# A change to a kernel

A Trainium2 kernel in Tile. Each change is traced through the code before it is run; then its result is given, and at the end why.

## The inputs

From the reference program:

~~~python
D_MODEL = 1024
BATCH = 1
SEQ = 1024
DEPTH = 2
CTX_LEN = 256
GRID_W = 64
HEAD_DIM = 64
NA_HEADS = 6
NA_WIN_ROWS = 8
NA_WIN_COLS = 16
GLA_HEADS = 4
GLA_DK = 32
GLA_DV = 64
GLA_RANK = 16
GLA_GATE_NORM = 16.0
GLA_CHUNK = 64
GQA_Q_HEADS = 6
GQA_KV_HEADS = 2
GQA_REP = GQA_Q_HEADS // GQA_KV_HEADS
Q_BLOCK = 128
ROPE_THETA = 10000.0
ROPE_AXIS_PAIRS = HEAD_DIM // 4
FFN_HIDDEN = ((8 * D_MODEL + 3 * 256 - 1) // (3 * 256)) * 256
NA_W = NA_HEADS * HEAD_DIM
GLA_KW = GLA_HEADS * GLA_DK
GLA_VW = GLA_HEADS * GLA_DV
GQA_QW = GQA_Q_HEADS * HEAD_DIM
GQA_KVW = GQA_KV_HEADS * HEAD_DIM
MIX_W = NA_W + GLA_VW + GQA_QW
IN_WIDTHS = (NA_W, NA_W, NA_W, GLA_KW, GLA_KW, GLA_VW, GLA_VW, 2 * GLA_RANK, GQA_QW, GQA_KVW, GQA_KVW)
IN_COLS = sum(IN_WIDTHS)
IN_SPLITS = [int(s) for s in np.cumsum(IN_WIDTHS)[:-1]]
DEEPNORM_ALPHA = (2.0 * DEPTH) ** 0.25
DEEPNORM_BETA = (8.0 * DEPTH) ** -0.25
LN_EPS = 1e-5
RMS_EPS = 1e-6
kernel_name = 'hybrid_na_gla_gqa_dit_block'
def setup_inputs(seed: int = 0) -> dict:
    key = jax.random.key(seed)
    ks = jax.random.split(key, 20)
    def nrm(k, shape, scale):
        return jax.random.normal(k, shape, jnp.float32) * scale
    L = DEPTH
    return {
        'x': nrm(ks[0], (BATCH, SEQ, D_MODEL), 1.0),
        'c': nrm(ks[1], (BATCH, D_MODEL), 1.0),
        'ctx': nrm(ks[2], (BATCH, CTX_LEN, D_MODEL), 1.0),
        'c_ctx': nrm(ks[3], (D_MODEL,), 1.0),
        'w_ada': nrm(ks[4], (L, D_MODEL, 6 * D_MODEL), 0.5 * D_MODEL ** -0.5),
        'b_ada': nrm(ks[5], (L, 6 * D_MODEL), 0.02),
        'w_in': nrm(ks[6], (L, D_MODEL, IN_COLS), D_MODEL ** -0.5),
        'na_rpb': nrm(ks[7], (L, NA_HEADS, 2 * NA_WIN_ROWS - 1, 2 * NA_WIN_COLS - 1), 0.1),
        'gla_wa2': nrm(ks[8], (L, 2, GLA_RANK, GLA_KW), GLA_RANK ** -0.5),
        'gla_ba': nrm(ks[9], (L, 2, GLA_KW), 0.02),
        'gla_norm_w': 1.0 + nrm(ks[10], (L, GLA_DV), 0.05),
        'gqa_qnorm_w': 1.0 + nrm(ks[11], (L, HEAD_DIM), 0.05),
        'gqa_knorm_w': 1.0 + nrm(ks[12], (L, HEAD_DIM), 0.05),
        'w_out': nrm(ks[13], (L, MIX_W, D_MODEL), DEEPNORM_BETA * MIX_W ** -0.5),
        'ln1_g': 1.0 + nrm(ks[14], (L, D_MODEL), 0.05),
        'ln1_b': nrm(ks[15], (L, D_MODEL), 0.02),
        'w_ffn_in': nrm(ks[16], (L, D_MODEL, 2 * FFN_HIDDEN), D_MODEL ** -0.5),
        'w_ffn_out': nrm(ks[17], (L, FFN_HIDDEN, D_MODEL), DEEPNORM_BETA * FFN_HIDDEN ** -0.5),
        'ln2_g': 1.0 + nrm(ks[18], (L, D_MODEL), 0.05),
        'ln2_b': nrm(ks[19], (L, D_MODEL), 0.02),
    }
def setup_inputs(seed=0):
    import zlib
    import numpy as np
    out = dict(_drawn_inputs(seed))
    spreads = {}
    factors = {'ctx': 6.248,
     'c_ctx': 3.201,
     'b_ada': 5.595,
     'na_rpb': 64.0,
     'gla_wa2': 7.341,
     'gla_ba': 35.387,
     'gla_norm_w': 8.0,
     'gqa_qnorm_w': 8.0,
     'gqa_knorm_w': 8.0}
    for name, (base, spread) in spreads.items():
        noise = np.random.default_rng([zlib.crc32(name.encode()), seed]).standard_normal(out[name].shape)
        drawn = base * np.exp(spread * noise) if base else spread * noise
        out[name] = jnp.asarray(drawn.astype(out[name].dtype))
    for name, factor in factors.items():
        out[name] = (out[name] * factor).astype(out[name].dtype)
    return out
~~~

## The kernel

This version passes the check below. Parts that the changes do not touch are left out, as marked.

~~~python
from contextlib import ExitStack
import concourse.bass as bass
import concourse.tile as tile
from concourse import mybir
from concourse._compat import with_exitstack
F32 = mybir.dt.float32
F32R = mybir.dt.float32r
U32 = mybir.dt.uint32
I32 = mybir.dt.int32
AF = mybir.ActivationFunctionType
ALU = mybir.AluOpType
AX = mybir.AxisListType
PSUM = bass.MemoryType.PSUM
NOSYNC = mybir.DependencyInfo(mybir.DependencyClass.NoSync, mybir.DependencyReason.DATA)
DRAM = bass.MemoryType.DRAM
P = 128
NL = 2
D = 1024
KT = 8
SEQ = 1024
CTX = 256
NT = SEQ + CTX
FF = 2816
NFF = FF // P
ALPHA = (2.0 * NL) ** 0.25
LN_EPS = 1e-5
RMS_EPS = 1e-6
NEG = -3.0e38
FULL = ((0, 512), (512, 512), (1024, 256))
LAT = ((0, 512), (512, 512))
HCH = (2, 2, 3, 3, 3, 3, 3, 3)
NSLOT = 31
LEAD = 2
LN_LO = 3
AFF1, AFF2, AFF3 = "p", "p", "a"
LNC = (512, 512, 512, 512)
GROUPS = ((LAT[0:1], LAT[1:2], ((1024, 256),)), (LAT[0:1], LAT[1:2]))
GROUPS2 = ((LAT[0:1], LAT[1:2], ((1024, 256),)), (LAT[0:1], LAT[1:2]))
AHEAD = 3
LOADAT = 3
SIDE0 = 3
STEPS = (2, 1)
UORD = ((0, 4, 1, 5, 2, 6, 3, 7, 8, 9),) * 2
NPH = (7, 8)
NFIRST = 3
TPOS = 0
CYLD = 2
ADAC = 1
PT5 = 5
KBP = 9
HPOOL = 6
ORD = (0, 1, 2, 3, 4, 5, 6, 7, 8, 9, 10, 11)
SPLITS = {6: (3,), 7: (4,), 8: (0, 1), 9: (2,), 10: (5,), 11: (6,)}
V_BADA, V_L1G, V_L1B, V_L2G, V_L2B, V_BA, V_GN, V_QN, V_KN, NV = 0, 48, 56, 64, 72, 80, 82, 83, 84, 85
C_ID, C_ROT, C_BLK, C_DIAG, C_HEAD, NC_ = 0, 128, 256, 320, 384, 386
@with_exitstack
def body(ctx: ExitStack, tc, xT, cT, w_ada, w_in, nbias, wa2, w_out, w_fi, w_fo, vecs, cc, consts, ropes, gmask, out):
    nc = tc.nc
    act, dve, pool, pe = nc.scalar, nc.vector, nc.gpsimd, nc.tensor
    const = ctx.enter_context(tc.tile_pool(name="const", bufs=1))
    slots = ctx.enter_context(tc.tile_pool(name="slots", bufs=NSLOT))
    wp = ctx.enter_context(tc.tile_pool(name="wp", bufs=2))
    tmp = ctx.enter_context(tc.tile_pool(name="tmp", bufs=4))
    small = ctx.enter_context(tc.tile_pool(name="small", bufs=4))
    mod_p = ctx.enter_context(tc.tile_pool(name="modp", bufs=1))
    ps_p = ctx.enter_context(tc.tile_pool(name="ps_p", bufs=2, space=PSUM))
    ps_q = ctx.enter_context(tc.tile_pool(name="ps_q", bufs=2, space=PSUM))
    ps_x = ctx.enter_context(tc.tile_pool(name="ps_x", bufs=2, space=PSUM))
    ps_a = ctx.enter_context(tc.tile_pool(name="ps_a", bufs=2, space=PSUM))
    spool = ctx.enter_context(tc.tile_pool(name="spool", bufs=3))
    apool = ctx.enter_context(tc.tile_pool(name="apool", bufs=2))
    dram = ctx.enter_context(tc.tile_pool(name="dram", bufs=1, space=DRAM))
    D1 = D4 = nc.scalar; D3 = nc.sync; D2 = D5 = nc.sync
    D6 = D7 = D8 = D9 = D10 = nc.sync
    def slot(dt=F32, name="sl"):
        return slots.tile([P, NT], dt, tag="s", name=name)
    def t512(name="t5"):
        return tmp.tile([P, 512], F32, tag="t5", name=name)
    def bank_p(name):
        return ps_p.tile([P, 512], F32, tag="p", name=name)
    def bank_q(name):
        return ps_q.tile([P, 512], F32, tag="q", name=name)
    def bank_x(name):
        return ps_x.tile([P, 512], F32, tag="x", name=name)
    def bank_a(name):
        return ps_a.tile([P, 512], F32, tag="a", name=name)
    def f(ap):
        return ap.bitcast(F32)
    cst = const.tile([P, NC_], F32, name="cst")
# ... lines 90 to 93 left out
    gmf = const.tile([P, 6, 64], F32, name="gm")
    nc.sync.dma_start(gmf, gmask)
    gm = gmf.bitcast(U32)
    ones = const.tile([P, 32], F32, name="ones")
    dve.memset(ones, 1.0)
    onesm = const.tile([P, P], F32, name="onesm")
    dve.memset(onesm, 1.0 / (32.0 * D))
    one1 = const.tile([P, 1], F32, name="one1")
    dve.memset(one1, 1.0)
    ccr = const.tile([P, KT, 2], F32, name="ccr")
    nc.sync.dma_start(ccr, cc)
    scc = const.tile([P, KT, 32], F32, name="scc")
    dve.memset(scc, 0.0)
    act.activation(scc[:, :, 0:2], ccr, AF.Silu)
    vec = [const.tile([P, NV], F32, name=f"vec{l}") for l in range(NL)]
    for l in range(NL):
        nc.sync.dma_start(vec[l], vecs[l])
    kn8 = [const.tile([P, 1], F32, name=f"kn8{l}") for l in range(NL)]
    for l in range(NL):
        dve.tensor_scalar(kn8[l], vec[l][:, V_KN:V_KN + 1], 0.125, None, ALU.mult)
    mod = [mod_p.tile([P, 6, KT, 2], F32, name=f"mod{l}") for l in range(NL)]
    adasel = const.tile([P, 2, 2], F32, name="adasel")
    quads = ident.rearrange("p (q b) -> p q b", b=32)
    dve.tensor_tensor(out=adasel, in0=quads[:, 0:4:2, 0:2], in1=quads[:, 1:4:2, 0:2], op=ALU.add)
    def ada_mm(ps, i, k, raw):
        q = 2 * i + k % 2
        pe.matmul(ps[32 * q:32 * q + 32, :], lhsT=scc[:, k, :], rhs=raw, start=(k < 2), stop=(k >= KT - 2))
    def ada_end(l, streams, ps, sel):
        sb = t512("adasb")
        act.copy(sb, ps)
        pv = bank_x("adav")
        for m in range(4):
            pe.matmul(pv[:, 4 * m:4 * m + 4], lhsT=sb[:, m * P:(m + 1) * P], rhs=sel, start=True, stop=True)
        for i, (part, half) in enumerate(streams):
            c0 = V_BADA + part * KT + half * 4
            dve.tensor_tensor(
                out=mod[l][:, part, half * 4:half * 4 + 4, :],
                in0=pv[:, 0:16].rearrange("p (m s) -> p m s", s=4)[:, :, 2 * i:2 * i + 2],
                in1=vec[l][:, c0:c0 + 4].unsqueeze(2).to_broadcast([P, 4, 2]), op=ALU.add)
    def ada_now(l, streams):
        ps = bank_p("adaps")
        for k in range(0, KT, 2):
            for i, (part, half) in enumerate(streams):
                col = part * D + half * 512
                raw = slot(F32, "adaw2")[:, :1024].rearrange("p (a b) -> p a b", a=2)
                nc.sync.dma_start(raw, w_ada[l, k * P:(k + 2) * P, col:col + 512].rearrange("(k p) f -> p k f", p=P))
                for j in range(2):
                    ada_mm(ps, i, k + j, raw[:, j])
        ada_end(l, streams, ps, adasel)
    ada_todo, ada_run, ada_st = [], [], {}
    def ada_later(l, parts):
        for part in parts:
            st = ((part, 0), (part, 1))
            ada_todo.extend((l, st, i, k) for k in range(KT) for i in range(2)) if l == 0 else \
                ada_todo.extend((l, st, i, k) for i in range(2) for k in range(KT))
    def ada_step(l, st, i, k, raw):
        if i == k == 0:
            ada_st["ps"] = bank_p("adaps") if l == 0 else None
        if l == 0:
            ada_mm(ada_st["ps"], i, k, raw)
            if i == 1 and k == KT - 1:
                ada_end(l, st, ada_st["ps"], adasel)
            return
        if k == 0:
            ada_st["acc"] = [spool.tile([P, 512], F32, tag="hl", name="adacc") for _ in range(2)]
        for s_, a in enumerate(ada_st["acc"]):
            if k == 0:
                dve.tensor_scalar(a, raw, scc[:, k, s_:s_ + 1], None, ALU.mult)
            else:
                dve.scalar_tensor_tensor(out=a, in0=raw, scalar=scc[:, k, s_:s_ + 1], in1=a, op0=ALU.mult, op1=ALU.add)
        if k == KT - 1:
            if i == 0:
                ada_st["ps"] = bank_a("adaps")
            for s_, a in enumerate(ada_st["acc"]):
                q = 2 * i + s_
                pe.matmul(ada_st["ps"][32 * q:32 * q + 32, :], lhsT=ones[:, 0:32], rhs=a, start=True, stop=True)
            if i == 1:
                ada_end(l, st, ada_st["ps"], ident[:, 0:P:32])
    def ada_tick(n):
        for t in ada_run:
            ada_step(*t)
        ada_run.clear()
        for _ in range(n):
            if ada_todo:
                l, st, i, k = ada_todo.pop(0)
                col = st[i][0] * D + st[i][1] * 512
                raw = apool.tile([P, 512], F32, tag="ada", name="adaw")
                gate(nc.sync.dma_start(raw, w_ada[l, k * P:(k + 1) * P, col:col + 512]), ada_st.get("after"))
                ada_run.append((l, st, i, k, raw))
    def ada_flush():
        while ada_todo or ada_run:
            ada_tick(2)
    mvec = {}
    def modvec(l, which, gcol=None, bcol=None, gl=None):
        A = mod_p.tile([P, KT, 2], F32, name=f"mA{l}{which}")
        B = mod_p.tile([P, KT, 2], F32, name=f"mB{l}{which}")
# ... lines 190 to 201 left out
    def split(dst_hi, dst_lo, src):
        act.copy(dst_hi, src)
        dve.tensor_tensor(out=dst_lo, in0=src, in1=f(dst_hi), op=ALU.subtract)
    def modulate(uh, ul, src, kt, l, which, t0, n, lo_eng):
        A, B = mvec[l, which]
        s = 0 if t0 < SEQ else 1
        u = t512("ut")
        dve.tensor_scalar(u[:, :n], src, A[:, kt, s:s + 1], B[:, kt, s:s + 1], ALU.mult, ALU.add)
        act.copy(uh[kt][:, t0:t0 + n], u[:, :n])
        lo_eng.tensor_tensor(out=ul[kt][:, t0:t0 + n], in0=u[:, :n], in1=f(uh[kt][:, t0:t0 + n]), op=ALU.subtract)
    def wunit(src, nk, cols, spare=False):
        raw = wp.tile([P, 1024], F32, tag="raw", name="wraw", bufs=2)
        if spare:
            hi, lo = slot(F32R, "whi2"), slot(F32R, "wlo2")
        else:
            hi = wp.tile([P, 1024], F32R, tag="whi", name="whi")
            lo = wp.tile([P, 1024], F32R, tag="wlo", name="wlo")
# ... lines 219 to 226 left out
    def w4(tag, name):
        return wp.tile([P, 1024], F32, tag=tag, name=name)
    def mm3(ps, wh, wl, xh, xl, t0, n, c0, cn, permuted=False, ks=None):
        nk = len(xh)
        o = ps[:cn, :n]
        if permuted and t0 < SEQ:
            def pick(t):
                return t[:, 0:SEQ].rearrange("p (r g c) -> p g r c", g=8, r=16)[:, t0 // P:(t0 + n) // P]
            o = o.rearrange("p (g r c) -> p g r c", r=16, c=8)
        else:
            def pick(t):
                return t[:, t0:t0 + n]
        for k in ks or range(nk):
            a, b = wh[:, k, c0:c0 + cn], wl[:, k, c0:c0 + cn]
            r, q = pick(xh[k]), pick(xl[k])
            pe.matmul(o, lhsT=a, rhs=r, start=(k == 0), stop=False)
            pe.matmul(o, lhsT=a, rhs=q, start=False, stop=False)
            ins = pe.matmul(o, lhsT=b, rhs=r, start=False, stop=(k == nk - 1))
        ada_st["after"] = ins
        return ins
    pace = {"n": 0, "every": 1, "steps": 2, "w": 0, "lo": 0}
    def dense(src, xh, xl, tcs, evac, cols=P, permuted=False):
        wh, wl = wunit(src, len(xh), cols)
        products(wh, wl, xh, xl, tcs, evac, cols, permuted)
    def dense_by_group(units, xh, xl, groups):
        ws = [wunit(src, len(xh), cols, i >= 2) for i, (src, _, cols, _) in enumerate(units)]
        for tcs in groups:
            for (wh, wl), (_, evac, cols, until) in zip(ws, units):
                products(wh, wl, xh, xl, [t for t in tcs if t[0] < until], evac, cols, False)
    def run(g):
        for _ in g:
            pass
    def products(*args):
        run(products_g(*args))
    def dense_g(src, xh, xl, tcs, evac, cols=P, permuted=False):
        wh, wl = wunit(src, len(xh), cols)
        yield from products_g(wh, wl, xh, xl, tcs, evac, cols, permuted)
    def products_g(wh, wl, xh, xl, tcs, evac, cols, permuted):
        for c0 in range(0, cols, P):
            cn = min(P, cols - c0)
            for (t0, n) in tcs:
                pace["n"] += 1
                if pace["n"] % pace["every"] == 0:
                    ada_tick(pace["steps"])
                ps = (bank_p, bank_q)[pace["n"] % 2]("mmps")
                mm3(ps, wh, wl, xh, xl, t0, n, c0, cn, permuted)
                evac(ps, t0, n, c0 // P)
                yield
    def rsqrt_cols(src, n, eps, rows=P):
        v = small.tile([P, 20], F32, tag="rq_v", name="rq_v", bufs=2)
        y = small.tile([P, 20], F32, tag="rq_y", name="rq_y", bufs=2)
        t = small.tile([P, 20], F32, tag="rq_t", name="rq_t", bufs=2)
        v, y, t = v[:rows, :n], y[:rows, :n], t[:rows, :n]
        dve.tensor_scalar(v, src, eps, None, ALU.add)
        dve.tensor_scalar(y.bitcast(I32), v.bitcast(I32), -0.5, 1597463007.0, ALU.mult, ALU.add)
        for _ in range(3):
            dve.tensor_tensor(out=t, in0=y, in1=y, op=ALU.mult)
            dve.scalar_tensor_tensor(out=t, in0=t, scalar=-0.5, in1=v, op0=ALU.mult, op1=ALU.mult)
            dve.scalar_tensor_tensor(out=y, in0=t, scalar=1.5, in1=y, op0=ALU.add, op1=ALU.mult)
        return y
    def fsum(src, n):
        ps = bank_x("fs")
        for kt in range(KT):
            q = kt % 4
            pe.matmul(ps[32 * q:32 * q + 32, :n], lhsT=ones[:, 0:32], rhs=src(kt), start=(kt < 4), stop=(kt >= 4))
        sb = t512("fssb")
        act.copy(sb[:, :n], ps[:, :n])
        return sb
    def affine(eng, t, g, b):
        if eng == "a":
            act.activation(t, t, AF.Identity, scale=g, bias=b)
        else:
            {"d": dve, "p": pool}[eng].tensor_scalar(t, t, g, b, ALU.mult, ALU.add)
    def pieces(tcs, m):
        return [(t, min(m, n)) for t0, n in tcs for t in range(t0, t0 + n, m)]
    NPOOL = 4
    NP3 = 3
    def layer_norm(z, t0, n, eps, consume, npool=NPOOL):
# ... lines 305 to 316 left out
        def sq(kt):
            q = t512("lnsq")
            act.activation(q[:, :n], z[kt][:, sl], AF.Square)
            return q[:, :n]
# ... lines 321 to 337 left out
    def rtile():
        return apool.tile([P, 512], F32, tag="ada", name="rr")
    def rms_bcast(sq, t0, n, rd, dst):
        m = n // 2
        w = m // 16
        ps = bank_x("msq")
# ... lines 344 to 347 left out
        sb = small.tile([P, 256], F32, tag="msb", name="msb", bufs=1)
        act.copy(sb[:, :m], ps[:, :m])
        rs = small.tile([P, 16], F32, tag="rs", name="rs", bufs=2)
# ... lines 351 to 354 left out
    def gate(ins, after):
        if after is not None:
            tc.add_manual_dep(ins.ins, after.ins.name, NOSYNC, reason="buffers in order of use")
        return ins
    def max_rows(mx, nb, Q2):
        nm = small.tile([P, 20], F32, tag="nm", name="nm", bufs=2)
        dve.tensor_scalar(nm[:, 0:nb].bitcast(F32R), mx, -1.0, None, ALU.mult)
        dve.scalar_tensor_tensor(out=nm[:, nb:2 * nb], in0=mx, scalar=-1.0, in1=nm[:, 0:nb],
                                 op0=ALU.mult, op1=ALU.subtract)
        ps = bank_x("nmT")
        pe.transpose(ps[:2 * nb, :P], nm[:, :2 * nb], ident)
        sb = small.tile([P, P], F32, tag="nmsb", name="nmsb", bufs=2)
        act.copy(sb[:2 * nb, :], ps[:2 * nb, :P])
        D4.dma_start(f(Q2[64:66, 0:nb * P]).rearrange("a (j p) -> a j p", p=P), sb[:2 * nb, :])
    def scoresT(ps, n, Kd, K2, k0, Qs, Q2, q0):
        i = pe.matmul(ps[:, :n], lhsT=Kd[:, k0:k0 + P], rhs=Qs[:, q0:q0 + n], start=True, stop=False)
        pe.matmul(ps[:, :n], lhsT=K2[0:66, k0:k0 + P], rhs=Q2[0:66, q0:q0 + n], start=False, stop=True)
        return i
    def take(av, fin, c0, n):
        act.copy(fin[:, c0:c0 + n], av[:, :n])
    def finish(l, h, fin, acc, cacc, dst, view):
        nat = 64 * (h % 2)
        w = 256 if cacc is None else 320
        ps = bank_x("sums")
# ... lines 379 to 387 left out
        ri = small.tile([P, 16], F32, tag="ri", name="ri", bufs=2)
# ... lines 389 to 404 left out
    INV = 640
    QUADS = ((0, 512), (512, 512))
    xs = dram.tile([D, NT], F32, name="xs")
    S_NK, S_NQ, S_GQ, S_GK = 0, 3, 6, 9
    sv = [[dram.tile([P, NT], F32, name=f"sv{l}_{i}") for i in range(4)] for l in range(NL)]
    srms = [[dram.tile([1, 2 * NT], F32, name=f"rr{l}_{i}") for i in range(10)] for l in range(NL)]
    rinv = [[dram.tile([1, NT], F32, name=f"ri{l}_{i}") for i in range(12)] for l in range(NL)]
    sp = [[dram.tile([2, 2, 66, NT], F32, name=f"sp{l}_{i}") for i in range(10)] for l in range(NL)]
# ... lines 413 to 417 left out
    for (t0, n) in FULL:
# ... lines 419 to 422 left out
    for l in range(NL):
        last = l == NL - 1
        V = vec[l]
        TOK = LAT if last else FULL
        CT = ((1024, 256),)
        def win(c0, n):
            return w_in[l, :, c0:c0 + n]
        def evac_copy(dst, scale=1.0):
            def ev(ps, t0, n, _):
                if scale == 1.0:
                    act.copy(dst[:, t0:t0 + n], ps[:, :n])
                else:
                    act.activation(dst[:, t0:t0 + n], ps[:, :n], AF.Copy, scale=scale)
            return ev
        lrT = slot(F32, "lrT")
        def ev_lr(ps, t0, n, _):
            act.copy(lrT[0:32, t0:t0 + n], ps[0:32, :n])
        gk, gq = slot(F32, "gk"), slot(F32, "gq")
        units = ((win(1920, 32), ev_lr, 32, NT), (win(1280, P), evac_copy(gk), P, NT),
                 (win(1152, P), evac_copy(gq, 32.0 ** -0.5), P, SEQ if last else NT))
        dense_by_group(units, uh, ul, GROUPS2[0] if l else (FULL[0:1], FULL[1:2], FULL[2:3]))
        pace["lo"] = 0
        dec = []
        wa = t512("wa")
        dve.memset(wa[0:32, 0:2 * P], 0.0)
        for e in range(2):
            nc.sync.dma_start(wa[16 * e:16 * e + 16, e * P:(e + 1) * P], wa2[l, e])
        for e in range(2):
            a = slot(F32, f"dec{e}")
            for (t0, n) in FULL:
                ps = bank_a("zps")
                pe.matmul(ps[:, :n], lhsT=wa[0:32, e * P:(e + 1) * P], rhs=lrT[0:32, t0:t0 + n], start=True, stop=True)
                ba = V[:, V_BA + e:V_BA + e + 1]
                mn = t512("zmn")
                dve.tensor_scalar(mn[:, :n], ps[:, :n], ba, 0.0, ALU.add, ALU.min)
                ab = t512("zab")
                act.activation(ab[:, :n], ps[:, :n], AF.Abs, bias=ba)
                act.activation(ab[:, :n], ab[:, :n], AF.Exp, scale=-1.0)
                act.activation(ab[:, :n], ab[:, :n], AF.Ln, bias=one1)
                dve.tensor_tensor(out=mn[:, :n], in0=mn[:, :n], in1=ab[:, :n], op=ALU.subtract)
                act.activation(a[:, t0:t0 + n], mn[:, :n], AF.Exp, scale=1.0 / 16.0)
            dec.append(a)
        Fd, Hd = dec
        Gd, Jd = slot(F32, "Gd"), slot(F32, "Jd")
        pool.memset(Gd, 1.0)
        pool.memset(Jd, 1.0)
        NQ = SEQ if last else NT
        A = [slots.tile([P, 10, 2, 64], F32, tag="s", name=f"A{i}") for i in range(2)]
        gqe = [slot(F32, f"gqe{e}") for e in range(2)]
        for e in range(2):
            act.activation(gqe[e][:, :NQ], gq[:, :NQ], AF.Copy, scale=cst[:, C_HEAD + e:C_HEAD + e + 1])
        X = [slots.tile([P, 2, 640], F32, tag="s", name=f"X{i}") for i in range(2)]
        NG = NQ // P
        xt = [(i, 640 * i, min(640, NQ - 640 * i)) for i in range(2)]
        def a_mm(p, ga, gb, xk_):
            ps = bank_a("aps")
            rows = slice(64 * p, 64 * p + 64)
            for g in range(ga, gb):
                for c in range(2):
                    i, o = divmod(2 * g + c, 10)
                    pe.matmul(ps[64 * c:64 * c + 64, (g - ga) * P:(g - ga + 1) * P].rearrange("p (h t) -> p h t", h=2),
                              lhsT=xk_[rows, g * P + c * 64:g * P + c * 64 + 64],
                              rhs=X[i][rows, :, o * 64:o * 64 + 64], start=True, stop=True)
            return (A[p][:, ga:gb].rearrange("p g h t -> p (g h) t"),
                    ps[:, :(gb - ga) * P].rearrange("p (g t) -> p g t", t=64), 2 * (gb - ga))
        abanks = [(p, g, min(g + 4, NG)) for g in range(0, NG, 4) for p in range(2)]
        for i, t0, n in xt:
            for e in range(2):
# ... lines 491 to 494 left out
        def hv(t, n, w):
            return t[:, :n].rearrange("p (b s w) -> p b s w", s=2, w=w)
# ... lines 497 to 514 left out
            def bc(ap):
                return ap.to_broadcast([P, nb, w])
# ... lines 517 to 520 left out
        def put(i, t0, n, src, scale=1.0):
            hi = spool.tile([P, 512], F32R, tag="hl", name="sphi")
            lo = spool.tile([P, 512], F32R, tag="hl", name="splo")
            act.activation(hi[:, :n], src, AF.Copy, scale=scale)
            dve.scalar_tensor_tensor(out=lo[:, :n], in0=src, scalar=scale, in1=f(hi[:, :n]),
                                     op0=ALU.mult, op1=ALU.subtract)
            D5.dma_start(sp[l][i][0, :, 0:64, t0:t0 + n], f(hi[:, :n]))
            D10.dma_start(sp[l][i][1, :, 0:64, t0:t0 + n], f(lo[:, :n]))
# ... lines 529 to 535 left out
        for i in range(3):
            dense(win(384 + i * P, P), uh, ul, FULL, lambda ps, t0, n, _, i=i: put(S_NK + i, t0, n, ps[:, :n], 0.125),
                  permuted=True)
            dense(win(i * P, P), uh, ul, TOK, lambda ps, t0, n, _, i=i: put(S_NQ + i, t0, n, ps[:, :n]), permuted=True)
        Vg = [slots.tile([P, 5, 256], F32, tag="s", name=f"Vg{i}") for i in range(2)]
        for m in range(2):
            vf = slot(F32, "vf")
            dense(win(1408 + m * P, P), uh, ul, FULL, evac_copy(vf))
            for g0, g1 in ((0, 4), (4, 5), (5, 9), (9, 10)):
                pt = bank_a("vt")
                for g in range(g0, g1):
                    pe.transpose(pt[:, (g - g0) * P:(g - g0 + 1) * P], vf[:, g * P:(g + 1) * P], ident)
                i, o = g0 // 5, g0 % 5
                act.copy(Vg[i][:, o:o + g1 - g0, m * P:(m + 1) * P],
                         pt[:, :(g1 - g0) * P].rearrange("p (g c) -> p g c", c=P))
        def vg(g):
            return Vg[g // 5][:, g % 5]
        NCH = 20
        tot = [small.tile([P, NCH], F32, tag=f"gtot{p}", name="gtot", bufs=1) for p in range(2)]
        FH = [slot(F32, f"FH{p}") for p in range(2)]
# ... lines 556 to 563 left out
        for e, src in enumerate((Gd, Jd)):
            kd = slot(F32, "kdt")
            for g0, g1 in ((0, 4), (4, 8), (8, 10)):
                pt = bank_a("kdp")
                for g in range(g0, g1):
                    pe.transpose(pt[:, (g - g0) * P:(g - g0 + 1) * P], src[:, g * P:(g + 1) * P], ident)
                act.copy(kd[:, g0 * P:g1 * P], pt[:, :(g1 - g0) * P])
            kdt.append(kd)
        order = (list(range(16, 20)) + list(range(16)), list(range(19, -1, -1)))
        S = []
        for p in range(2):
            St = [slots.tile([P, 10, P], F32, tag="s", name=f"S{p}{i}") for i in range(2)]
            S.append(St)
            pool.memset(St[0], 0.0)
            pool.memset(St[1], 0.0)
            for par in range(2):
                for g0, g1 in ((0, 8), (8, 10)):
                    pt = bank_a("inc")
                    for g in range(g0, g1):
                        for e in range(2):
                            for hh in range(2):
                                h, r0 = 2 * p + hh, 64 * e + 32 * hh
                                pe.matmul(pt[r0:r0 + 32, (g - g0) * 64:(g - g0 + 1) * 64],
                                          lhsT=kdt[e][64 * par:64 * par + 64, g * P + 32 * h:g * P + 32 * h + 32],
                                          rhs=vg(g)[64 * par:64 * par + 64, h * 64:(h + 1) * 64], start=True, stop=True)
                    for e in range(2):
                        d = (par if e == 0 else par - 1)
                        runs = [(g0, g1)]
                        if e == 0 and par == 1:
                            runs = [(0, 7)] if g0 == 0 else [(8, 9), (9, 10)]
                        elif e == 1 and par == 0 and g0 == 0:
# ... lines 595 to 612 left out
        def norm_rope(i, wcol):
            unit = []
            def ev(ps, t0, n, _):
                if not unit:
                    unit.append(slot(F32, "gsrc"))
                src = unit[0][:, t0:t0 + n]
                rr = rtile()[:, :n]
                sq = t512("gsq")
                act.activation(src, ps[:, :n], AF.Copy, scale=wcol)
                act.activation(sq[:, :n], ps[:, :n], AF.Square)
                rms_bcast(sq, t0, n, srms[l][i], rr)
                if t0 < SEQ:
                    sl = slice(t0, t0 + n)
                    rp = bank_x("rot")
                    pe.matmul(rp[:, :n], lhsT=rotm, rhs=src, start=True, stop=True)
                    r2 = t512("rt2")
                    dve.tensor_tensor(out=r2[:, :n], in0=rp[:, :n], in1=sinT[:, sl], op=ALU.mult)
                    pool.tensor_tensor(out=src, in0=src, in1=cosT[:, sl], op=ALU.mult)
                    dve.tensor_tensor(out=src, in0=src, in1=r2[:, :n], op=ALU.add)
                pool.tensor_tensor(out=src, in0=src, in1=rr, op=ALU.mult)
                put(i, t0, n, src)
            return ev
        def v_unit(i):
            def ev(ps, t0, n, _):
                vf, vt = t512("vraw"), spool.tile([P, 512], F32, tag="hl", name="vt")
                act.copy(vf[:, :n], ps[:, :n])
                pt = bank_a("nvt")
                for b in range(0, n, P):
                    pe.transpose(pt[:, b:b + P], vf[:, b:b + P], ident)
                act.copy(vt[:, :n], pt[:, :n])
                D2.dma_start(sv[l][i][:, t0:t0 + n], vt[:, :n])
            return dense_g(win(768 + i * P if i < 3 else 2464, P), uh, ul, FULL, ev, permuted=(i < 3))
        gqa_units = [dense_g(win(2336, P), uh, ul, FULL, norm_rope(S_GK, kn8[l][:, 0:1]))]
        for i in range(3):
            gqa_units.append(dense_g(win(1952 + i * P, P), uh, ul, TOK, norm_rope(S_GQ + i, V[:, V_QN:V_QN + 1])))
        v_units = [v_unit(i) for i in range(4)]
        def gate_unit(i):
            def ev(ps, t0, n, _):
                g = t512("gate")
                act.activation(g[:, :n], ps[:, :n], AF.Silu)
                o = o_gl[i][:, t0:t0 + n]
                pool.tensor_tensor(out=o, in0=o, in1=g[:, :n], op=ALU.mult)
            return dense_g(win(1664 + i * P, P), uh, ul, TOK, ev)
        units = [(gqa_units + v_units + [gate_unit(0), gate_unit(1)])[i] for i in UORD[l]]
        o_gl = []
        tokg = [(0, 8, 0, 512)] + ([] if last else [(8, 2, 1024, 128)])
        def gla_out(pr):
            O = slot(F32, "gO")
            o_gl.append(O)
            for (g0, ng, t0, _) in tokg:
                for par in range(2):
                    ps = bank_a("ops")
                    first = True
                    for g in range(g0, g0 + ng):
                        c = 2 * g + par
                        pe.matmul(ps[:, (g - g0) * 64:(g - g0 + 1) * 64], lhsT=S[pr][par][:, g, :],
                                  rhs=FH[pr][:, c * 64:c * 64 + 64], start=first, stop=False)
                        first = False
                    for g in range(g0, g0 + ng):
                        for hh in range(2):
                            h = 2 * pr + hh
                            pe.matmul(ps[64 * hh:64 * hh + 64, (g - g0) * 64:(g - g0 + 1) * 64],
                                      lhsT=vg(g)[64 * par:64 * par + 64, h * 64:(h + 1) * 64],
                                      rhs=A[pr][64 * par:64 * par + 64, g, hh, :], start=False,
                                      stop=(g == g0 + ng - 1))
# ... lines 678 to 680 left out
        def gla_norm(pr):
            O = o_gl[pr]
            for (t0, n) in TOK:
                sl = slice(t0, t0 + n)
                sq = t512("osq")
                act.activation(sq[:, :n], O[:, sl], AF.Square)
                rr = rtile()[:, :n]
                rms_bcast(sq, t0, n, srms[l][pr], rr)
                dve.scalar_tensor_tensor(out=O[:, sl], in0=O[:, sl], scalar=V[:, V_GN:V_GN + 1], in1=rr,
                                         op0=ALU.mult, op1=ALU.mult)
                yield
        NBQ = NQ // P
# ... lines 693 to 695 left out
        def opens(h):
            i = ORD.index(h)
            return last_b.get(ORD[i - AHEAD] if i >= AHEAD else -1, first_a.get(ORD[i - 1] if i else -1))
        def load_k(i, e, after):
            Kd, K2 = slot(F32R, "Kd"), slot(F32R, "K2")
            gate(nc.sync.dma_start(f(Kd), sp[l][i][0:1, e, 0:64].to_broadcast([2, 64, NT])), after)
            gate(nc.sync.dma_start(f(K2[0:66, :]), sp[l][i][1, e]), after)
            return Kd, K2
        def load_q(i, e, after):
            Qs, Q2 = slot(F32R, "Qs"), slot(F32R, "Q2")
            gate(nc.sync.dma_start(f(Qs[:, :NQ]), sp[l][i][:, e, 0:64, :NQ]), after)
            gate(nc.sync.dma_start(f(Q2[0:64, :NQ]), sp[l][i][0, e, 0:64, :NQ]), after)
            return Qs, Q2
        def na_load(h):
# ... lines 710 to 717 left out
            B = w4("raw", "B")
            BT = slot(F32, "BT")
            gate(nc.sync.dma_start(B[:, 0:896], nbias[l, h, 0]), after)
            gate(nc.sync.dma_start(BT[:, :896], nbias[l, h, 1]), after)
            heads[h] = (Kd, K2, Qs, Q2, BT, B)
        def na_a(h):
            Kd, K2, Qs, Q2, BT, B = heads[h]
            mx = small.tile([P, 10], F32, tag="mx", name="mx", bufs=2)
            mc = small.tile([P, 8], F32, tag="mc", name="mc", bufs=2)
            for j in range(NBQ):
                q2 = Qs[:, j * P:(j + 1) * P]
                sc_ = (bank_x if h > 1 else bank_p)("sctx")
                ins = pe.matmul(sc_[:, :256], lhsT=q2, rhs=Kd[:, SEQ:NT], start=True, stop=True)
                first_a.setdefault(h, ins)
                if j >= 8:
                    dve.tensor_reduce(out=mx[:, j:j + 1], in_=sc_[:, :256], axis=AX.X, op=ALU.max)
                    yield
                    continue
                dve.tensor_reduce(out=mc[:, j:j + 1], in_=sc_[:, :256], axis=AX.X, op=ALU.max)
                g0, g1 = max(0, j - 1), min(7, j + 1) + 1
                n = (g1 - g0) * P
                sl_ = bank_p("slat")
                pe.matmul(sl_[:, :n], lhsT=q2, rhs=Kd[:, g0 * P:g1 * P], start=True, stop=True)
                b0 = 384 if j == 0 else (640 if j == 7 else 0)
                dve.tensor_tensor_reduce(out=sl_[:, :n], in0=sl_[:, :n], in1=B[:, b0:b0 + n], scale=1.0,
                                         scalar=mc[:, j:j + 1], op0=ALU.add, op1=ALU.max, accum_out=mx[:, j:j + 1])
                yield
            max_rows(mx[:, :NBQ], NBQ, Q2)
        def ga_view(o, q0, m):
            return ((o[:, q0:q0 + 2 * m].rearrange("p (q m) -> p q m", q=2), None),)
        def na_view(o, q0, m):
            if q0 >= SEQ:
                return ga_view(o, q0, m)
            o = o[:, 0:SEQ].rearrange("p (r g c) -> p g r c", g=8, c=8)
            return [(o[:, (q0 + q * m) // P:(q0 + q * m + m) // P], q) for q in range(2)]
        def na_b(h):
# ... lines 754 to 758 left out
            V = lambda kb: Vt[pr][:, kb * P + 64 * e:kb * P + 64 * e + 64]
# ... lines 760 to 774 left out
            def rest(g, pt):
                j0, j1 = max(0, g - 1), min(7, g + 1) + 1
                n = (j1 - j0) * P
                pool.tensor_tensor(out=acc[:, j0 * P:j1 * P], in0=acc[:, j0 * P:j1 * P], in1=pt[:, :n], op=ALU.add)
                for i in range(2):
                    a0, a1 = max(j0, 4 * i), min(j1, 4 * i + 4)
                    if a0 < a1:
                        pe.matmul(av[64 * i:64 * i + 64, (a0 - 4 * i) * P:(a1 - 4 * i) * P], lhsT=V(g),
                                  rhs=pt[:, (a0 - j0) * P:(a1 - j0) * P], start=False, stop=(g == 4))
            todo = None
            for g in order:
# ... lines 786 to 789 left out
                pt = tmp.tile([P, 512], F32, tag="t5", name="ptl")
# ... lines 791 to 810 left out
        tails = []
        def tail(h, av, acc, Kd, K2, Qs, Q2, V, o, view):
            fin = slot(F32, "fin")
            take(av, fin, 0, 512)
            cacc = []
            if not last:
                yield from ctx_q(fin, Kd, K2, Qs, Q2, V, cacc)
            finish(l, h, fin, acc, cacc[0] if cacc else None, o, view)
        def finish_now(av, acc, n, c0, o):
            ps = bank_x("sums")
            for i in range(2):
                for q in range(2):
                    pe.matmul(ps[64 * i + 32 * q:64 * i + 32 * q + 32, :n], lhsT=ones[:, 0:32],
                              rhs=acc[:, n * i:n * i + n], start=True, stop=True)
            rc = t512("rc")
            for i in range(2):
                rows = slice(64 * i, 64 * i + 64)
                sl = slice(c0 + n * i, c0 + n * i + n)
                if i == 0:
                    dve.reciprocal(rc[:, :n], ps[:, :n])
                dve.tensor_tensor(out=o[64:128, sl], in0=av[rows, :n], in1=rc[rows, :n], op=ALU.mult)
                split_o(7, act, dve, sl)
        def ctx_q(fin, Kd, K2, Qs, Q2, V, res):
            av = bank_a("cav")
            pt = slot(F32, "ptq")[:, :768].rearrange("p (a b) -> p a b", a=3)
            for i, kb in enumerate((8, 9)):
                ps = bank_q("sTc")
                scoresT(ps, 256, Kd, K2, kb * P, Qs, Q2, SEQ)
                act.activation(pt[:, i], ps[:, :256], AF.Exp)
                for e in range(2):
                    pe.matmul(av[64 * e:64 * e + 64, :P], lhsT=V(kb), rhs=pt[:, i, e * P:e * P + P],
                              start=(i == 0), stop=(i == 1))
                if i < CYLD:
                    yield
            pool.tensor_tensor(out=pt[:, 2], in0=pt[:, 0], in1=pt[:, 1], op=ALU.add)
            res.append(pt[:, 2])
            if fin is None:
                res.append(av)
            else:
                take(av, fin, 512, P)
        gkv = {}
        def ga_load(h):
            kv = h // 3
            after = opens(6 + h)
            if h == 0:
                Vt[3] = slot(F32, "Vt")
                gate(nc.sync.dma_start(Vt[3], sv[l][3]), after)
            if h % 3 == 0:
                gkv[kv] = load_k(S_GK, kv, after)
            Kd, K2 = gkv[kv]
            if h % 2 == 0:
                o_ga.append(slot(F32, "ao"))
            heads[6 + h] = load_q(S_GQ + h // 2, h % 2, after)
        def ga_a(h):
            Qs, Q2 = heads[6 + h]
            Kd, _ = gkv[h // 3]
            m3 = small.tile([P, 10, 3], F32, tag="m3", name="m3", bufs=2)
            if not last:
                dve.memset(m3, NEG)
            for j in range(NBQ):
                for i, (c0, n) in enumerate(FULL):
                    if j >= 8 and c0 < SEQ:
                        continue
                    ps = (bank_x if (3 * j + i) % 4 > 1 else bank_p)("gs")
                    ins = pe.matmul(ps[:, :n], lhsT=Qs[:, j * P:(j + 1) * P], rhs=Kd[:, c0:c0 + n],
                                    start=True, stop=True)
                    first_a.setdefault(6 + h, ins)
                    dve.tensor_reduce(out=m3[:, j, i:i + 1], in_=ps[:, :n], axis=AX.X, op=ALU.max)
                yield
            mx = small.tile([P, 10], F32, tag="mx", name="gmx", bufs=2)
# ... lines 881 to 891 left out
            def rest(kb, pt, prev):
                for i in range(2):
                    pe.matmul(av[64 * i:64 * i + 64, :], lhsT=Vk(kb), rhs=pt[i], start=(kb == 0), stop=(kb == 9))
                if kb:
                    for i, eng in enumerate((pool if kb < KBP and h < HPOOL else dve, dve)):
                        eng.tensor_tensor(out=acc[:, i], in0=prev[i] if kb == 1 else acc[:, i], in1=pt[i],
                                          op=ALU.add)
# ... lines 899 to 924 left out
        def load(i):
            if i < 12:
                i = ORD[i]
                (na_load if i < 6 else ga_load)(i if i < 6 else i - 6)
        def stage_a(i):
            i = ORD[i]
            return na_a(i) if i < 6 else ga_a(i - 6)
        def stage_b(i):
            i = ORD[i]
            return na_b(i) if i < 6 else ga_b(i - 6)
        def outs():
            for pr in range(2):
                yield from gla_out(pr)
            for pr in range(2):
                yield from gla_norm(pr)
        def starts():
            for i in range(LEAD):
                load(i)
                yield from stage_a(i)
            load(LEAD)
        def weave(main, other, skip, steps):
            n = 0
            for u in main:
                for _ in u:
                    n += 1
                    for _ in range(steps if n > skip else 0):
                        next(other, 0)
            run(other)
# ... lines 953 to 956 left out
        def split_o(i, e0, e1, sl=None):
            o = o_na[i] if i < 3 else (o_gl[i - 3] if i < 5 else o_ga[i - 5])
            if oh_all[i] is None:
                oh_all[i], ol_all[i] = slot(F32R, "oh"), slot(F32R, "ol")
            a, b = oh_all[i], ol_all[i]
            sl = sl or slice(0, NQ)
            act.copy(a[:, sl], o[:, sl])
            e1.tensor_tensor(out=b[:, sl], in0=o[:, sl], in1=f(a[:, sl]), op=ALU.subtract)
# ... lines 965 to 977 left out
        ga1 = mod_p.tile([P, KT, 2], F32, name=f"ga1{l}")
        dve.tensor_scalar(ga1, mod[l][:, 2], 1.0 / ALPHA, None, ALU.mult)
        aGB = mod_p.tile([P, 2, KT], F32, name=f"aGB{l}")
# ... lines 981 to 992 left out
        def ev_res(g, m):
            def ev(ps, t0, n, c):
                s = 0 if t0 < SEQ else 1
                zz = z[m + c][:, t0:t0 + n]
                dve.scalar_tensor_tensor(out=zz, in0=ps[:, :n], scalar=g[:, m + c, s:s + 1], in1=zz,
                                         op0=ALU.mult, op1=ALU.add)
            return ev
# ... lines 1000 to 1011 left out
                def consume(kt, sl, t0=t0, n=n):
                    modulate(u2h, u2l, z[kt][:, sl], kt, l, 1, t0, n, dve)
                    affine(AFF1, z[kt][:, sl], aGB[:, 0, kt:kt + 1], aGB[:, 1, kt:kt + 1])
                layer_norm(z, t0, n, LN_EPS / ALPHA ** 2, consume)
        def hidden_units(i, a_, b_):
            sg = slot(F32, "sg")
            def ev_g(ps, t0, n, _):
                act.activation(sg[:, t0:t0 + n], ps[:, :n], AF.Silu)
            def ev_h(ps, t0, n, _):
                sl = slice(t0, t0 + n)
                dve.tensor_tensor(out=sg[:, sl], in0=ps[:, :n], in1=sg[:, sl], op=ALU.mult)
                act.copy(a_[:, sl], sg[:, sl])
                dve.tensor_tensor(out=b_[:, sl], in0=sg[:, sl], in1=f(a_[:, sl]), op=ALU.subtract)
            return ((w_fi[l, :, i * P:(i + 1) * P], ev_g, P, NT),
                    (w_fi[l, :, FF + i * P:FF + (i + 1) * P], ev_h, P, NT))
        def hidden_out(i0, nh, hh, hl, tcs):
            for m in range(0, KT, 2):
                dense(w_fo[l, i0 * P:(i0 + nh) * P, m * P:(m + 2) * P], hh, hl, tcs, ev_res(mod[l][:, 5], m), cols=256)
# ... lines 1030 to 1062 left out
                def consume2(kt, sl, t0=t0, n=n):
                    if not last:
                        modulate(uh, ul, z[kt][:, sl], kt, l + 1, 0, t0, n, dve)
                    affine(AFF3 if last else AFF2, z[kt][:, sl], V[:, V_L2G + kt:V_L2G + kt + 1],
                           V[:, V_L2B + kt:V_L2B + kt + 1])
                    if last:
                        nc.sync.dma_start(out[kt * P:(kt + 1) * P, sl], z[kt][:, sl])
                    elif t0 < SEQ:
                        nc.sync.dma_start(xs[kt * P:(kt + 1) * P, sl], z[kt][:, sl])
                layer_norm(z, t0, n, LN_EPS, consume2, NP3 if last else NPOOL)
def constants():
# ... lines 1074 to 1100 left out
    cs = np.stack([np.tile(np.cos(ang).T, (2, 1)), np.tile(np.sin(ang).T, (2, 1))]).astype(np.float32)
# ... lines 1102 to 1117 left out
def kernel(x, c, ctx, c_ctx, w_ada, b_ada, w_in, na_rpb, gla_wa2, gla_ba, gla_norm_w, gqa_qnorm_w, gqa_knorm_w,
# ... lines 1119 to 1124 left out
    def feat(a):
        a = np.asarray(a)
        return a.reshape(-1, P).T
    cst, ropes, gm = constants()
    vecs = np.stack([
        np.concatenate([feat(b_ada[l]), feat(ln1_g[l]), feat(ln1_b[l]), feat(ln2_g[l]), feat(ln2_b[l]),
                        feat(gla_ba[l]), feat(np.tile(gla_norm_w[l], 2)), feat(np.tile(gqa_qnorm_w[l], 2)),
                        feat(np.tile(gqa_knorm_w[l], 2))], axis=1) for l in range(NL)])
# ... lines 1133 to 1136 left out
    ins = {
        'xT': np.asarray(x)[0].T, 'cT': np.asarray(ctx)[0].T, 'w_ada': w_ada, 'w_in': w_in, 'nbias': nbias,
        'wa2': gla_wa2, 'w_out': w_out, 'w_fi': w_ffn_in, 'w_fo': w_ffn_out, 'vecs': vecs, 'cc': cc,
        'consts': cst, 'ropes': ropes, 'gmask': gm,
# ... lines 1141 to 1143 left out
    for name, a in ins.items():
        a = np.ascontiguousarray(a)
        arrays[f"in_{name}_dram"] = a
        args.append(nc.dram_tensor(f"in_{name}_dram", a.shape, _mybir.dt.from_np(a.dtype), kind="ExternalInput").ap())
    args.append(nc.dram_tensor("out_0_dram", (D, SEQ), F32, kind="ExternalOutput").ap())
    with _tile.TileContext(nc, schedule_with_timeline_sim=True) as tc:
        body(tc, *args)
    r = _run(nc, [arrays], core_ids=[0])
    return np.ascontiguousarray(r.results[0]["out_0_dram"].T)[None]
~~~

## The check

Each version is built for the chip and then run in the instruction-level simulator with its race detector on. The run must end, and the outputs must be finite and agree with the reference within bounds. A version can fail by a data race, a semaphore race, a deadlock, NaN or inf, wrong values, a read of memory that it has not written, or a refusal by the build. The simulator fills memory that was never written with NaN and refuses most reads of bytes that still belong to an earlier tile. Tile gives a tile its slot at its first write; tiles of one tag take their slots in the order in which the code first writes them, while other ready work may be reordered; a deadlock over slots is found when the kernel is built. The race detector takes semaphore waits and drains, with what follows from them, as order. Queue order serves between TensorE's matmuls and transposes, except in the row-tile case below; on another engine it does not order a compute instruction's write after an earlier compute instruction's read, whatever the distance. It also counts as data races, when nothing orders them, two engines on one PSUM bank and 32-partition quadrant, reads included; two matmuls from different row tiles of one tiling mode into one bank and quadrant; and two Pool instructions in which different Q7 cores both read or both write the same 16 partitions, the cores being counted from each operand's start partition. A wait on an engine's compute instruction covers its earlier compute instructions. Most reads of SBUF or PSUM bytes last written under another tensor's name are refused, padding included.

## Change 1, to the kernel above

~~~diff
--- before.py
+++ after.py
@@ -40,9 +40,10 @@
 LOADAT = 3
 SIDE0 = 3
 STEPS = (2, 1)
-UORD = ((0, 4, 1, 5, 2, 6, 3, 7, 8, 9),) * 2
+UORD = ((0, 4, 1, 2, 3, 9, 6, 8, 5, 7), (0, 4, 1, 5, 2, 8, 3, 9, 6, 7))
 NPH = (7, 8)
 NFIRST = 3
+GT = 1
 TPOS = 0
 CYLD = 2
 ADAC = 1
@@ -64,9 +65,9 @@
     small = ctx.enter_context(tc.tile_pool(name="small", bufs=4))
     mod_p = ctx.enter_context(tc.tile_pool(name="modp", bufs=1))
     ps_p = ctx.enter_context(tc.tile_pool(name="ps_p", bufs=2, space=PSUM))
-    ps_q = ctx.enter_context(tc.tile_pool(name="ps_q", bufs=2, space=PSUM))
+    ps_q = ctx.enter_context(tc.tile_pool(name="ps_q", bufs=3, space=PSUM))
     ps_x = ctx.enter_context(tc.tile_pool(name="ps_x", bufs=2, space=PSUM))
-    ps_a = ctx.enter_context(tc.tile_pool(name="ps_a", bufs=2, space=PSUM))
+    ps_a = ctx.enter_context(tc.tile_pool(name="ps_a", bufs=1, space=PSUM))
     spool = ctx.enter_context(tc.tile_pool(name="spool", bufs=3))
     apool = ctx.enter_context(tc.tile_pool(name="apool", bufs=2))
     dram = ctx.enter_context(tc.tile_pool(name="dram", bufs=1, space=DRAM))
@@ -148,7 +149,7 @@
                 ada_todo.extend((l, st, i, k) for i in range(2) for k in range(KT))
     def ada_step(l, st, i, k, raw):
         if i == k == 0:
-            ada_st["ps"] = bank_p("adaps") if l == 0 else None
+            ada_st["ps"] = bank_a("adaps") if l == 0 else None
         if l == 0:
             ada_mm(ada_st["ps"], i, k, raw)
             if i == 1 and k == KT - 1:
@@ -268,7 +269,7 @@
                 pace["n"] += 1
                 if pace["n"] % pace["every"] == 0:
                     ada_tick(pace["steps"])
-                ps = (bank_p, bank_q)[pace["n"] % 2]("mmps")
+                ps = bank_q("mmps")
                 mm3(ps, wh, wl, xh, xl, t0, n, c0, cn, permuted)
                 evac(ps, t0, n, c0 // P)
                 yield
@@ -442,26 +443,24 @@
                  (win(1152, P), evac_copy(gq, 32.0 ** -0.5), P, SEQ if last else NT))
         dense_by_group(units, uh, ul, GROUPS2[0] if l else (FULL[0:1], FULL[1:2], FULL[2:3]))
         pace["lo"] = 0
-        dec = []
         wa = t512("wa")
         dve.memset(wa[0:32, 0:2 * P], 0.0)
         for e in range(2):
             nc.sync.dma_start(wa[16 * e:16 * e + 16, e * P:(e + 1) * P], wa2[l, e])
+        dec = [slot(F32, f"dec{e}") for e in range(2)]
+        neg = [slot(F32, f"neg{e}") for e in range(2)]
         for e in range(2):
-            a = slot(F32, f"dec{e}")
+            ba = V[:, V_BA + e:V_BA + e + 1]
             for (t0, n) in FULL:
-                ps = bank_a("zps")
+                ps = bank_p("zps")
                 pe.matmul(ps[:, :n], lhsT=wa[0:32, e * P:(e + 1) * P], rhs=lrT[0:32, t0:t0 + n], start=True, stop=True)
-                ba = V[:, V_BA + e:V_BA + e + 1]
-                mn = t512("zmn")
-                dve.tensor_scalar(mn[:, :n], ps[:, :n], ba, 0.0, ALU.add, ALU.min)
-                ab = t512("zab")
-                act.activation(ab[:, :n], ps[:, :n], AF.Abs, bias=ba)
-                act.activation(ab[:, :n], ab[:, :n], AF.Exp, scale=-1.0)
-                act.activation(ab[:, :n], ab[:, :n], AF.Ln, bias=one1)
-                dve.tensor_tensor(out=mn[:, :n], in0=mn[:, :n], in1=ab[:, :n], op=ALU.subtract)
-                act.activation(a[:, t0:t0 + n], mn[:, :n], AF.Exp, scale=1.0 / 16.0)
-            dec.append(a)
+                dve.tensor_scalar(neg[e][:, t0:t0 + n], ps[:, :n], ba, 0.0, ALU.add, ALU.min)
+                act.activation(dec[e][:, t0:t0 + n], ps[:, :n], AF.Abs, bias=ba)
+        ins = [act.activation(a, a, AF.Exp, scale=-1.0) for a in dec][-1]
+        ins = [gate(act.activation(a, a, AF.Ln, bias=one1), ins if GT else None) for a in dec][-1]
+        for a, b in zip(dec, neg):
+            dve.tensor_tensor(out=b, in0=b, in1=a, op=ALU.subtract)
+            gate(act.activation(a, b, AF.Exp, scale=1.0 / 16.0), ins if GT else None)
         Fd, Hd = dec
         Gd, Jd = slot(F32, "Gd"), slot(F32, "Jd")
         pool.memset(Gd, 1.0)
@@ -475,7 +474,7 @@
         NG = NQ // P
         xt = [(i, 640 * i, min(640, NQ - 640 * i)) for i in range(2)]
         def a_mm(p, ga, gb, xk_):
-            ps = bank_a("aps")
+            ps = bank_p("aps")
             rows = slice(64 * p, 64 * p + 64)
             for g in range(ga, gb):
                 for c in range(2):
@@ -542,7 +541,7 @@
             vf = slot(F32, "vf")
             dense(win(1408 + m * P, P), uh, ul, FULL, evac_copy(vf))
             for g0, g1 in ((0, 4), (4, 5), (5, 9), (9, 10)):
-                pt = bank_a("vt")
+                pt = bank_p("vt")
                 for g in range(g0, g1):
                     pe.transpose(pt[:, (g - g0) * P:(g - g0 + 1) * P], vf[:, g * P:(g + 1) * P], ident)
                 i, o = g0 // 5, g0 % 5
@@ -564,7 +563,7 @@
         for e, src in enumerate((Gd, Jd)):
             kd = slot(F32, "kdt")
             for g0, g1 in ((0, 4), (4, 8), (8, 10)):
-                pt = bank_a("kdp")
+                pt = bank_p("kdp")
                 for g in range(g0, g1):
                     pe.transpose(pt[:, (g - g0) * P:(g - g0 + 1) * P], src[:, g * P:(g + 1) * P], ident)
                 act.copy(kd[:, g0 * P:g1 * P], pt[:, :(g1 - g0) * P])
@@ -578,7 +577,7 @@
             pool.memset(St[1], 0.0)
             for par in range(2):
                 for g0, g1 in ((0, 8), (8, 10)):
-                    pt = bank_a("inc")
+                    pt = bank_p("inc")
                     for g in range(g0, g1):
                         for e in range(2):
                             for hh in range(2):
@@ -636,7 +635,7 @@
             def ev(ps, t0, n, _):
                 vf, vt = t512("vraw"), spool.tile([P, 512], F32, tag="hl", name="vt")
                 act.copy(vf[:, :n], ps[:, :n])
-                pt = bank_a("nvt")
+                pt = bank_p("nvt")
                 for b in range(0, n, P):
                     pe.transpose(pt[:, b:b + P], vf[:, b:b + P], ident)
                 act.copy(vt[:, :n], pt[:, :n])
@@ -661,7 +660,7 @@
             o_gl.append(O)
             for (g0, ng, t0, _) in tokg:
                 for par in range(2):
-                    ps = bank_a("ops")
+                    ps = (bank_p if par else bank_a)("ops")
                     first = True
                     for g in range(g0, g0 + ng):
                         c = 2 * g + par
@@ -831,7 +830,7 @@
                 dve.tensor_tensor(out=o[64:128, sl], in0=av[rows, :n], in1=rc[rows, :n], op=ALU.mult)
                 split_o(7, act, dve, sl)
         def ctx_q(fin, Kd, K2, Qs, Q2, V, res):
-            av = bank_a("cav")
+            av = bank_x("cav")
             pt = slot(F32, "ptq")[:, :768].rearrange("p (a b) -> p a b", a=3)
             for i, kb in enumerate((8, 9)):
                 ps = bank_q("sTc")
~~~

### Trace

1. The hunks in order.
 - `UORD` becomes two different permutations of the ten units; `GT = 1` is new.
 - `ps_q` goes from 2 to 3 bufs, `ps_a` from 2 to 1.
 - `ada_step` for `l == 0` takes its accumulator from `bank_a` instead of `bank_p`.
 - `products_g` takes every `mmps` from `bank_q`.
 - The decay block swaps `mn`/`ab` (tag `t5`) for `dec` and `neg` (tag `s`), works on whole `[P, 1280]` tiles, and gates the Ln and last Exp passes.
 - `zps`, `aps`, `vt`, `kdp`, `inc` and `nvt` move from tag `a` to `p`; `ops` with par 1 moves to `p`; `cav` moves to `x`.

2. PSUM space. The pools are `ps_p` 2, `ps_q` 3, `ps_x` 2 and `ps_a` 1, which is 8 banks. The Trainium skill's PSUM page gives 8 banks of 2 KiB per partition, and each tile is `[P, 512]` F32, exactly one bank. It fits with nothing to spare. SBUF pools do not change size, since `neg` takes slots inside the 31 of `slots`.

3. Decay coverage. For each e the three chunks of `FULL`, (0,512), (512,512) and (1024,256), write `neg[e][:, t0:t0 + n]` and `dec[e][:, t0:t0 + n]`. Together they cover columns 0 to 1279, all of `NT`. The later `act.activation(a, a, AF.Exp, scale=-1.0)` reads whole tiles under the same name, with every byte written. Closed.

4. Decay arithmetic. Before: min(z+ba, 0) − ln(1 + exp(−|z+ba|)), then exp of that over 16. After: `neg` holds min(z+ba, 0); `dec` becomes |z+ba|, then exp(−·), then Ln with `bias=one1`. Next `b = b - a` and `dec = exp(b/16)`. These are the same values, only computed over the whole width. `Fd, Hd = dec` keeps its order.

5. Does either PSUM reader of `zps` collide? VectorE's min and ScalarE's Abs both read one bank. Tile sees two engines on one tile and orders them, as its bank tracking does for any same-bank pair within a tensor. Both precede the release of the `p` slot, so the next tile that takes this bank waits for both.

6. The gates. In `ins = [gate(act.activation(a, a, AF.Ln, ...), ins ...) for a in dec][-1]` the comprehension reads the earlier `ins`, the Exp on `dec[1]`, because the assignment comes after evaluation. So Ln on `dec[0]` and `dec[1]` follow Exp on `dec[1]`, and the last Exps follow Ln on `dec[1]`. Every edge goes forward in code, on one engine. Real data edges are tracked separately, so a NoSync edge takes no wait away. No cycle arises.

7. Slots at the decay block. Live there are `uh`/`ul` 16, `lrT`, `gk`, `gq`, two `dec`, two `neg`, which makes 23, plus at most two spare weight tiles. That is 25 of 31. Then `Gd`, `Jd`, `A` 2, `gqe` 2 and `X` 2 ask for 8 more. `neg`, `lrT` and the spare tiles are released by work that needs none of those 8. With them gone the count is 18 + 2 + 8 = 28. The wait can always end.

8. Single `a` bank and `adaps` in layer 0. It is held from i = k = 0 until `ada_end` at i = 1, k = 7, that is 16 entries, two per product. Which printed code between those points takes tag `a`? `zps`, `aps`, `vt`, `kdp`, `inc` and `nvt` are all off it now. Only `ops` with par 0 and the left-out parts of `na_b` and `ga_b` can remain.
 By default pace, products before the units are 9 + 18 + 6 = 33. That is 66 entries popped, so four parts (64 entries) would finish by then. Where `ada_later` is called is left out.

9. If `adaps` were still open at `ops`, would that lock? The `ops` matmul waits for `ada_end`. The ada matmuls need `raw`, whose DMA is gated on the last `mm3` matmul, and `mm3` needs a `q` bank, freed by its evacuation. Most evacuations do not touch `ops`, and other ready work may be issued ahead. Only a gate unit's evacuation reads `o_gl`. A lock needs a long overlap that the count in step 8 does not give.

10. Products on three `q` banks. Each `mmps` is written by `mm3` and read by `evac`. The evacuations take `p` (`nvt`), `x` (`msq`, `rot`) or nothing. No evacuation asks for another `q`, so no nesting. `sTc` in `ctx_q` is also single-use per trip.

11. `ops`. For each (pr, token group) par 0 takes `a`, par 1 takes `p`. The first matmul has `start=first`, which clears the bits of the bank in all four quadrants; later column groups find clear bits and overwrite; the K=64 matmuls then add. That depends on having one bank per group, which still holds. The `inc` and `aps` row tiles 0 and 64 go to separate `p` tiles; a bank is reused only after its reader.

12. `cav` on `x`. It is held across `yield`s, leaving one `x` bank for `sctx`, `nmT`, `sums`, `gs`. Each printed one of those is taken and evacuated by itself, and none reads `cav`. `cav` needs `sTc` from `q` and an Exp. No cycle in the printed lines. `take(av, fin, 512, P)` still reads 128 columns, all written.

13. Unit order and Python lists. Does a gate unit reach `o_gl[i]` before it exists, or before its norm? Layer 0: units 0, 4, 1, 2, 3 come before unit 9, three trips each, 15. `weave` with skip `SIDE0` = 3 (its call is left out) gives 12 trips with work, so at least 12 `next` calls. If `gla_out` yields once per bank, it has 4 per pair, 8 in all; then `gla_norm(0)` has 3 and `gla_norm(1)` 3. Call 12 ends with chunk 0 of pair 1 normed.
 Unit 9's chunk 0 then multiplies a normed chunk, and each later trip norms the next chunk first. With 2 steps there are 24 calls against 14. Unit 8 follows later.

14. Layer 1: units 0, 4, 1, 5, 2 make 3+3+2+3+2 = 13 trips before unit 8, giving 10 calls against 4 + 4 = 8. Norm precedes gate.

15. V units against their readers. In layer 0, with `NPH` = 7, units 8, 5, 7 fall in the second part beside `starts`. Unit 5 writes `sv[0][1]`, needed for head 2. `starts` yields 10 for each of heads 0 and 1, then `load(LEAD)` at call 21. Nine trips at 2 steps make 18 calls, and unit 5 ends at trip 6, so `load(2)` comes after it. Heads 0 and 1 need unit 4, done early. In layer 1, unit 6 serves heads 4 and 5, loaded later.

16. Weighing. The bank sum, the written ranges, the arithmetic and the gates close on printed lines. What remains open is hidden: the `weave` calls, the call of `ada_later`, the `yield` of `gla_out` and the use of tag `a` in `na_b`/`ga_b`. The riskiest new access is the gate multiply on `o_gl[1]`, closed by the trip counts of `weave`; next is the single `a` bank. The forecast is a pass, with a slot deadlock as the likeliest alternative.

Verdict before the run: it passes the check (chance of passing: 77 in 100).

### Result

The version deadlocked.

~~~text
DeadlockException: Deadlock detected!
Tile m3_5782 (needed by I-5783, InstMemset from kernel.py::868) is waiting for a slot of tag 'm3' (without tag= or offset=, a tile's tag is its name) of pool 'small' (bufs=2); all of that tag's slots are held by m3_5321, m3_5550.
Tile ops_2795 (needed by I-2796, InstMatmult from kernel.py::667) is waiting for a slot of tag 'a' of pool 'ps_a' (bufs=1); all of that tag's slots are held by adaps_2606.
Tile whi_3758 (needed by I-3761, InstTensorCopy from kernel.py::223) is waiting for a slot of tag 'whi' (without tag= or offset=, a tile's tag is its name) of pool 'wp' (bufs=2); all of that tag's slots are held by whi_3222, whi_3469.
Tile mmps_3227 (needed by I-3228, InstMatmult from kernel.py::243) is waiting for a slot of tag 'q' of pool 'ps_q' (bufs=3); all of that tag's slots are held by mmps_2947, mmps_3029, mmps_3134.
Tile wraw_4014 (needed by I-4017, InstDMACopy from kernel.py::222) is waiting for a slot of tag 'raw' of pool 'wp' (bufs=2); all of that tag's slots are held by wraw_3757, wraw_3905.
If the tiles on a line above must be live at the same time, raise bufs= for their tag or give some of them another tag.
  line 1148, in kernel: with _tile.TileContext(nc, schedule_with_timeline_sim=True) as tc:
~~~

## Trying a fix

The `ops` line: ops_2795 needs the only `ps_a` bank, held by adaps_2606. With `ps_a` at 1, layer 0's `adaps` was moved to `a` while par 0 of `ops` stayed there. `adaps` closes only in `ada_end`, several products later. Its remaining weight DMAs are gated on later `mm3` matmuls; these need `q` banks, all three held by mmps_2947, mmps_3029 and mmps_3134. Those evacuations likely wait for `gsrc`, which follows the unwritten `gO` in tag `s`, and `gO` waits for `ops`. Step 9 overlooked that tag order. The other lines look like backlog. One repair is to keep `ops` off a bank that an open `adaps` holds. `p` already serves par 1; returning `adaps` there would hold one of two banks during `inc`.

~~~diff
--- before.py
+++ after.py
@@ -661,5 +661,5 @@
             for (g0, ng, t0, _) in tokg:
                 for par in range(2):
-                    ps = (bank_p if par else bank_a)("ops")
+                    ps = bank_p("ops")
                     first = True
                     for g in range(g0, g0 + ng):
~~~

Both `ops` parities now rotate through two `p` banks, which no open `adaps` holds, so `gO` can be written and the later products can reach `ada_end`. The PSUM total stays at 8 banks, and each group still has its own bank. Remaining risks are hidden: `av` in `na_b` and `ga_b` may need the single `a` bank twice, or `cav` may crowd the two `x` banks. A pass is somewhat likelier than another deadlock. Chance of passing: 64 in 100.

The patched version passed the check.

The run confirms that moving par 0 of `ops` to `p` removes the deadlock; the patched version was not run on a chip. It cures the fault, giving up that line's split over `a` and `p`. "Its remaining weight DMAs are gated on later `mm3` matmuls" guesses at left-out pace as the way back. By default pace, and if the left-out `weave` call skips three trips, those matmuls all come before the product that waits for a `q` bank. Returning layer 0's `adaps` to `p` is untested.

## Why change 1 failed

The pair that the try names is the fault: layer 0's `adaps` and par 0 of `ops` on one `a` bank. `adaps` is released only after `act.copy(sb, ps)` in `ada_end`, at the sixteenth entry of its part, and `ops` falls in between.

The message does not print the way back. The likely link is `adasb` rather than the weight DMAs. While `gsrc` is unwritten, `rot` has no source and `rt2` (tag `t5`) cannot be written. `adasb`, later in tag `t5`, must follow `rt2`. So `adaps` waits for `adasb`, `adasb` by way of `rt2`, `gsrc` and `gO` for `ops`, and `ops` for `adaps`. That `gO` is first written from `ops` is inferred, in the try as here: the lines after the `ops` matmuls are left out.

The rule is from the check's text: tiles of one tag are first written in code order. Before the change, layer 0's `adaps` was on `p` and `ops` on `a`, so an open `adaps` did not hold the bank that `ops` needed.

On a chip. The build stops while the instructions are being ordered, so no program exists and nothing reaches a chip.

The trace in hindsight. Step 8 found the pair but dismissed it: "four parts (64 entries) would finish by then". Its 33 products pop 66 entries, so if a fifth part of layer 0 is queued, entries 65 and 66 are already popped. They run at the tick of the first unit product, which opens a fifth `adaps`. Entry 80 is popped at product 40 and run at product 41's tick. If the left-out `weave` call skips `SIDE0` = 3 trips, the first `ops` comes after product 37, inside that span. The call of `ada_later` is left out too: if the queue is filled only after the nine products of `dense_by_group`, the other 24 pop 48 entries, and the fourth part's `adaps` opens at product 35's tick and is open at that `ops` too.

Step 9 then claimed "Only a gate unit's evacuation reads `o_gl`" and that other ready work may go ahead. It tested data reads and forgot the order of first writes within a tag. Its conclusion "A lock needs a long overlap that the count in step 8 does not give" is false: one `adaps` still open at one `ops` was enough, once its `adasb` had to follow an `rt2` that waits for `gO`. `slot(F32, "gO")`, `slot(F32, "gsrc")`, `t512("rt2")` and `t512("adasb")` are all printed. Step 10 listed what the evacuations take as "`p` (`nvt`), `x` (`msq`, `rot`) or nothing" and left out the `s` slot of `gsrc`. Step 16 did name a slot deadlock as the likeliest alternative.

To carry over. When a long-lived accumulator comes to share a tag with another tile and can hold the last slot that this tile needs, list the tiles that the accumulator's release must follow, counting first-write order in every shared tag. Check that none depends on the waiting tile.
